# A change to a kernel

A Trainium2 kernel in raw Bass. Each change is traced through the code before it is run; then its result is given, and at the end why.

## The inputs

From the reference program:

~~~python
D_MODEL = 1024
BATCH = 1
SEQ = 512
DEPTH = 2
NSA_HEADS = 8
NSA_GROUPS = 2
NSA_HPG = NSA_HEADS // NSA_GROUPS
NSA_DK = 64
NSA_DV = 64
CMP_BLOCK = 32
CMP_STRIDE = 16
SLC_BLOCK = 64
N_SELECT = 16
WINDOW = 512
MLA_HEADS = 8
MLA_NOPE = 64
MLA_ROPE = 32
MLA_V = 64
MLA_Q_RANK = 384
MLA_KV_RANK = 256
ROPE_THETA = 10000.0
D_FF = 2816
N_MOD = 9
Q_BLOCK = 128
NORM_EPS = 1e-6
IN_SPLITS = (
    NSA_HEADS * NSA_DK,
    NSA_GROUPS * NSA_DK,
    NSA_GROUPS * NSA_DV,
    NSA_GROUPS * NSA_DK,
    NSA_GROUPS * NSA_DV,
    NSA_GROUPS * NSA_DK,
    NSA_GROUPS * NSA_DV,
    3 * NSA_HEADS,
    MLA_Q_RANK,
    MLA_KV_RANK,
    MLA_ROPE,
    2 * D_MODEL,
)
IN_TOTAL = sum(IN_SPLITS)
DEPTH_2 = 1
N_BRANCH = 4
BRANCH_WIDTH = 512
ML_HEADS = 4
ML_DK = 128
ML_DV = 128
FX_HEADS = 4
FX_DH = 128
LRU_WIDTH = 512
LRU_BLOCKS = 8
LRU_BLOCK = 64
CONV_WIDTH = 4
LRU_C = 8.0
GLA_HEADS = 4
GLA_DK = 64
GLA_DV = 128
GLA_RANK = 16
GLA_TAU = 16.0
D_FF_2 = 4 * D_MODEL
CHUNK = 64
def setup_inputs(seed=0):
    out = dict(first_inputs(seed))
    for name, value in second_inputs(seed + 1).items():
        if name != "x":
            out[name + "_2"] = value
    return out
def setup_inputs(seed=0):
    import zlib
    import numpy as np
    out = dict(_drawn_inputs(seed))
    spreads = {}
    factors = {'mla_q_norm': 8.0, 'mla_kv_norm': 3.878, 'fx_qnorm_g_2': 2.933, 'fx_knorm_g_2': 2.751}
    for name, (base, spread) in spreads.items():
        noise = np.random.default_rng([zlib.crc32(name.encode()), seed]).standard_normal(out[name].shape)
        drawn = base * np.exp(spread * noise) if base else spread * noise
        out[name] = __import__('jax').numpy.asarray(drawn.astype(out[name].dtype))
    for name, factor in factors.items():
        out[name] = (out[name] * factor).astype(out[name].dtype)
    return out
~~~

## The kernel

This version passes the check below. Parts that the changes do not touch are left out, as marked.

~~~python
S = 512
DM = 1024
FF1 = 22
FF2 = 32
NRAW = 5
NW = 3
AHEAD = 2
CHUNK_FF = 11
def chunks(n, step):
    return [(a, min(step, n - a)) for a in range(0, n, step)]
def plan():
    t, side = [], []
# ... lines 13 to 17 left out
    def pair(n0, c0, n1, c1):
        t.append((n0, 0, 8, c0 * 128, 128, True))
        t.append((n1, 0, 8, c1 * 128, 128, True))
    def ffn(g, u, d, nf, ahead=False):
        for a, n in chunks(nf, CHUNK_FF):
            for j in range(a, a + n):
                if ahead and j < 4:
# ... lines 25 to 33 stand in the diff
                        fm(u, 8, j)
            for m in range(8):
                for k0, nk in chunks(n, 8):
# ... lines 37 to 84 left out
        for m in range(8):
            fm("zg", 8, 8 * n + m)
    def merge(n):
# ... lines 88 to 94 stand in the diff
    merge(0)
    for c in range(8):
        fm("zfx", 8, c)
# ... lines 98 to 115 left out
def columns():
    at, n = {}, 0
# ... lines 118 to 123 left out
        at[name] = (n, w)
        n += w
    return at, n
class Signal:
    def __init__(self, sem):
        self.sem, self.n, self.at, self.counted = sem, 0, {}, False
    def up(self, *keys, frees=None):
        self.n += 1
        for k in keys + ((("free", frees),) if frees else ()):
            if self.counted:
                assert self.at[k] >= self.n, k
            else:
                self.at[k] = self.n
        return self.sem, 1
    def mark(self, key):
        assert not self.counted or self.at[key] == self.n, key
        self.at[key] = self.n
    def now(self):
        return self.sem, self.n
    def __getitem__(self, key):
        return self.sem, self.at[key] if self.counted else 0
# ... lines 145 to 147 left out
    def wait_ge(self, sem, n):
        if self.seen.get(sem.name, 0) < n:
            self.seen[sem.name] = n
            if self.eng is not None:
                self.eng.wait_ge(sem, n)
# ... lines 153 to 161 left out
    def get(self, name, k0, c0):
        t = self.todo[self.i]
        assert (t[0], t[1], t[3]) == (name, k0, c0), (t, name, k0, c0)
        self.i += 1
        return self.i - 1
class Clock:
    def __init__(self, n):
        self.n, self.m, self.k, self.done = n, 0, 0, []
    def step(self):
        at = (self.m, self.k)
# ... lines 172 to 186 left out
def program(nc, A, OUT):
# ... lines 188 to 191 left out
    MUL, ADD, SUB, MAX, MIN = ALU.mult, ALU.add, ALU.subtract, ALU.max, ALU.min
    todo = plan()
    cols, ncol = columns()
    slot, before, split = {}, {}, [i for i, t in enumerate(todo) if t[5]]
# ... lines 196 to 201 left out
    def sb(ctx, name, shape, dt=F32):
        return ctx.enter_context(nc.sbuf_tensor(f"s_{name}", shape, dt))
    ps = [top.enter_context(nc.psum_tensor(f"ps{i}", [128, 512], F32)) for i in range(8)]
    cst = sb(top, "cst", [128, ncol])
    x = sb(top, "x", [128, 8, 512])
    raw = [sb(top, f"raw{i}", [128, 1024]) for i in range(NRAW)]
    wh = [sb(top, f"wh{i}", [128, 1024], F32R) for i in range(NW)]
    wl = [sb(top, f"wl{i}", [128, 1024], F32R) for i in range(NW)]
    uh = sb(top, "uh", [128, 8, 512], F32R)
    ul = sb(top, "ul", [128, 8, 512], F32R)
    acc = sb(top, "acc", [128, 512])
    tmp = [sb(top, f"tmp{i}", [128, 512]) for i in range(4)]
    mod = sb(top, "mod", [128, 144])
    small = sb(top, "small", [128, 96])
    with ExitStack() as c:
# ... lines 217 to 219 left out
        more = sb(c, "more", [128, 512])
# ... lines 221 to 246 left out
    with ExitStack() as c:
        merged = sb(c, "merged", [128, 8, 512])
        bh, bl = sb(c, "bh", [128, 4, 512], F32R), sb(c, "bl", [128, 4, 512], F32R)
        sg = sb(c, "sg", [128, 8, 512])
        bgh = sb(c, "bgh", [128, 32])
# ... lines 252 to 257 stand in the diff
            lcol = sb(d, "lcol", [128, 4, 4])
            lv = sb(d, "lv", [128, 4, 512])
            lE = [sb(d, f"lE{i}", [128, 512]) for i in range(4)]
        with ExitStack() as d:
# ... lines 262 to 285 left out
    def col(name, i=0, n=1):
        a, w = cols[name]
        assert i + n <= w
        return cst[:, a + i:a + i + n]
# ... lines 290 to 310 left out
    def sem(name):
        return top.enter_context(nc.semaphore(name))
# ... lines 313 to 317 left out
    s_pe, s_act, s_dve, s_pool = (Signal(sem(n)) for n in ("pe_done", "act_done", "dve_done", "pool_done"))
# ... lines 319 to 325 left out
    bank_of = {}
    def bank(g):
        return ps[bank_of[g]]
# ... lines 329 to 334 left out
    def tensor_engine(pe, TE):
        tiles = Tiles(todo)
        ring = [list(range(8)), 0]
        in_bank, gate_now = {}, {}
        def take(g, b=None):
            if b is None:
                b = ring[0][ring[1] % len(ring[0])]
                ring[1] += 1
            last = in_bank.get(b)
            in_bank[b] = g
            bank_of[g] = b
            if last is not None:
                for s in (s_act, s_dve):
                    if ("free", last) in s.at:
                        pe.wait_ge(*s["free", last])
            return ps[b]
        def get(name, k0, c0):
            i = tiles.get(name, k0, c0)
            if todo[i][5]:
                pe.wait_ge(*s_lo["lo", i])
            else:
                pe.wait_ge(*landed(i))
            return i
# ... lines 358 to 361 left out
        def three(o, i, k, h, l, first, last):
            TE.matmul(o, w_hi(i, k), h, start=first, stop=False)
            TE.matmul(o, w_lo(i, k), h, start=False, stop=False)
            return TE.matmul(o, w_hi(i, k), l, start=False, stop=last)
        def fm(g, name, nk, c, h, l, key, k0=0, r0=0):
            o = take(g)
            for a, n in chunks(nk, 8):
                i = get(name, k0 + a, c * 128)
                for j in range(n):
                    k = a + j
                    pe.wait_ge(*s_dve[(*key, r0 + k)])
# ... lines 373 to 375 left out
        def fm_pair(g0, n0, c0, g1, n1, c1, key):
            i0, i1 = get(n0, 0, c0 * 128), get(n1, 0, c1 * 128)
            o0, o1 = take(g0), take(g1)
            for k in range(8):
                pe.wait_ge(*s_dve[(*key, k)])
                a = three(o0[:, :], i0, k, uh[:, k, :], ul[:, k, :], k == 0, k == 7)
# ... lines 382 to 387 stand in the diff
                i = get(name, k0, 0)
                for b in range(4):
                    o = os[b][:, 0:w]
                    for j in range(n):
                        k = k0 + j
                        pe.wait_ge(*s_dve[(*key, k)])
# ... lines 394 to 399 left out
        def sums(o, at, ap):
            for b in range(4):
                ins = TE.matmul(o[:, at + b:at + b + 1], ap[:, sl(b)], ones[:, 0:1], start=True, stop=True)
            return ins
        def row(g, dg):
            o = take(g)
            for b in range(4):
# ... lines 407 to 412 stand in the diff
                pe.wait_ge(*wait)
                sums(o, 0, ap).then_inc(*s_pe.up(("ps", ("ms", st, j))))
            row(("r", st), dg)
        def ffn(st, first=False):
            _, g, u, d, nf = stages[st]
            tiles.side = list(ADA.get(st, []))
            if first:
                four = [(x_, st, j) for j in range(4) for x_ in "gu"]
                os = []
                for k in range(8):
# ... lines 423 to 426 left out
                    for n, f in enumerate(four):
                        c = 4 * (n % 2) + n // 2
                        if k == 0:
                            os.append(take(f))
                        h, lo = wh[slot[i]][:, sl(c)], wl[slot[i]][:, sl(c)]
                        TE.matmul(os[n][:], h, uh[:, k, :], start=k == 0, stop=False)
                        TE.matmul(os[n][:], lo, uh[:, k, :], start=False, stop=False)
                        ins = TE.matmul(os[n][:], h, ul[:, k, :], start=False, stop=k == 7)
                        if n == 7 or k == 7:
                            ins.then_inc(*s_pe.up(*([("w", i)] if n == 7 else []), *([("ps", f)] if k == 7 else [])))
            for a0, n in chunks(nf, CHUNK_FF):
# ... lines 438 to 446 stand in the diff
                for m in range(8):
                    fm(("d", st, a0, m), d, n, m, fh, fl, ("h", st), a0, a0)
# ... lines 449 to 451 left out
        def tail(st):
            return [(acc, s_pool["sq", st]), (tmp[1], s_act["tail", st])]
# ... lines 454 to 462 left out
        def mix(l):
# ... lines 464 to 473 left out
            for j16 in range(2):
                t = [get(f"c1{n}{l}", 0, j16 * 1024) for n in "kv"]
                for jj in range(16):
                    j = 16 * j16 + jj
                    for i in range(2):
                        pe.wait_ge(*s_dve["kv", st, i])
                        src = kv[i][j16].rearrange("p (n s) -> p n s", s=16)[:, j16:j16 + 31, jj]
                        for g in range(2):
                            gs = slice(64 * g, 64 * g + 64)
                            ins = TE.matmul(o[g][32 * i:32 * i + 31, 0:64], src[gs], raw[t[i] % NRAW][gs, 64 * jj:64 * jj + 64], start=j == 0, stop=j == 31)
                            if jj == 15 and i == 1:
                                ins.then_inc(*s_pe.up(*([("raw", t[0]), ("raw", t[1])] if g else []), *([("ps", ("c1", st, g))] if j16 else [])))
# ... lines 486 to 496 left out
            TE.matmul(o[:, 128:256], mq[:, 7, 160:288], raw[i % NRAW][:, 128:256], start=True, stop=True).then_inc(*s_pe.up(("raw", i), ("ps", ("c2", st))))
# ... lines 498 to 541 left out
            for t in range(len(pairs) + 3):
# ... lines 543 to 568 left out
                if 0 <= t - 3 < len(pairs):
# ... lines 570 to 578 left out
                    for j in range(i + 1):
                        for g in range(2):
                            pe.wait_ge(*s_act["pt", (st, n + g)])
                            at = 128 * br + 64 * g if kind == "nsa" else 128 * h + 64 * g
                            v = (vt if kind == "nsa" else mv)[:, j, at:at + 64]
                            ins = TE.matmul(o[g], v, mT[(n + g) % 4][:, sl(j)], start=kind == "mla" and j == 0, stop=j == i and (kind == "mla" or br == 1))
                            if j == i:
                                last = g == 1 and i == 3 and (kind == "mla" or br == 1)
                                ins.then_inc(*s_pe.up(("pv", (st, n + g)), *([("ps", both)] if last else [])))
# ... lines 588 to 590 left out
            ring[1] = 4
            for m in range(8):
                for x_, h_, l_ in (("A", oAh, oAl), ("B", oBh, oBl)):
                    fm(("w" + x_, st, m), f"w{x_.lower()}{l}", 4, m, h_, l_, ("o" + x_, st))
# ... lines 595 to 600 stand in the diff
            if k == 0:
                gate_now["at"] = (take(g, b), get("zg", 0, 128 * (8 * c.n + m)))
            o, i = gate_now["at"]
            three(o[:, :], i, 2 * k, uh[:, 2 * k, :], ul[:, 2 * k, :], k == 0, False)
            ins = three(o[:, :], i, 2 * k + 1, uh[:, 2 * k + 1, :], ul[:, 2 * k + 1, :], False, k == 3)
# ... lines 606 to 613 left out
        def head_norm(br, sq, c):
# ... lines 615 to 621 left out
            for h in range(4):
                row(("hr", br, h), tmp[h])
            fill(c, -c.k % 4)
            fill(c, 4)
        def merge(n, c):
            while c.m < 8:
                fill(c, 1)
            s_pe.mark(("before merge", n))
            for m in range(8):
# ... lines 631 to 640 stand in the diff
            o = take(("acol",))
            pe.wait_ge(*s_dve["ai"])
            for j in range(4):
                ins = TE.transpose(o[:, 4 * j:4 * j + 4], lai[:, sl(j)], ident[0:4, 0:4])
            ins.then_inc(*s_pe.up(("ps", ("acol",))))
            for h in range(4):
                sel = col("sel", 128 * h, 128)[0:4, :]
                mb, eb = take(("mb", h)), take(("eb", h))
# ... lines 649 to 652 left out
                for j in range(4):
                    n = 512 - 128 * j
                    o = take(("mS", h, j))
                    pe.wait_ge(*s_act["lqk", 7])
                    TE.matmul(o[:, 0:n], lqk[:, 4 + h, sl(j)], lqk[:, h, 128 * j:512], start=True, stop=True).then_inc(*s_pe.up(("ps", ("mS", h, j))))
# ... lines 658 to 788 left out
        for k in range(4):
            pe.wait_ge(*s_dve["sq0 pair", k])
            ins = sums(o, 4 * k, uf(2 * k + 1))
        ins.then_inc(*s_pe.up(("ps", ("ms", "f10", 0))))
        row(("r", "f10"), tmp[3])
        for l in range(2):
            if l:
                norm("f11", tail("f11"), tmp[2])
            ffn(f"f1{l}", l == 0)
            norm(f"m{l}", tail(f"m{l}"), tmp[2])
# ... lines 799 to 819 stand in the diff
        rounded = [0]
        def get(name, k0, c0, ahead=AHEAD):
            i = tiles.get(name, k0, c0)
            while rounded[0] <= min(i + ahead, len(todo) - 1):
                t = rounded[0]
                rounded[0] += 1
                if todo[t][5]:
                    n = todo[t][2] * todo[t][4]
                    act.wait_ge(*landed(t))
                    if before[t] is not None:
                        act.wait_ge(*s_pe["w", before[t]])
                    SC.activation(wh[slot[t]][:, 0:n], raw[t % NRAW][:, 0:n], ACT.Copy).then_inc(*s_hi.up(("hi", t)))
            return i
# ... lines 833 to 843 left out
        def fm_pair(n0, c0, n1, c1):
            get(n0, 0, c0 * 128)
            get(n1, 0, c1 * 128, 1)
# ... lines 847 to 852 stand in the diff
        def apply(st, n, dst, shift=None, before_k=None):
            for k in range(n):
                if before_k:
                    before_k(k)
                act.wait_ge(*s_dve["ap", st, k])
                if shift is None:
                    SC.activation(dst[:, k, :], tmp[k % 4][:], ACT.Copy).then_inc(*s_act.up(("uh", st, k)))
                else:
                    SC.activation(dst[:, k, :], tmp[k % 4][:], ACT.Identity, bias=shift(k), scale=1.0).then_inc(*s_act.up(("uh", st, k)))
        def square(st, m, dst):
# ... lines 863 to 868 stand in the diff
        def ffn(st, after, first=False):
            _, g, u, d, nf = stages[st]
            tiles.side = list(ADA.get(st, []))
# ... lines 872 to 881 stand in the diff
                        act.wait_ge(*s_dve["h", st, jj - 4])
                    SC.activation(s[:], bank(("g", st, jj))[:], ACT.Silu if u else ACT.Relu).then_inc(*s_act.up(("gate", st, jj), frees=("g", st, jj)))
                    if u and jj and not (first and jj < 4):
                        fm(u, 8, jj, 0, st)
                    act.wait_ge(*s_dve["prod", st, jj])
                    if a0:
                        act.wait_ge(*s_pe["ps", ("d", st, a0 - CHUNK_FF, 7)])
                    SC.activation(fh[:, j, :], s[:], ACT.Copy).then_inc(*s_act.up(("hh", st, jj)))
                for m in range(8):
                    fm(d, n, m, a0, st)
                    if a0 + n == nf and st == "f21":
                        act.wait_ge(*s_dve["x", after, m])
                        if m == 0:
                            SC.activation(more[:], x[:, 0, :], ACT.Square, scale=col("fin")).then_inc(*s_act.up(("fin", 0)))
                        elif m < 7:
# ... lines 897 to 907 stand in the diff
            act.wait_ge(*s_pe["end", st])
            act.wait_ge(*s_dve["end", st])
            act.wait_ge(*s_pool["end", st])
        def exps(st, n, u, P, F):
# ... lines 912 to 914 left out
            SC.activation(p[:, 0:L], p[:, 0:L], ACT.Exp, bias=few(F, n, 0), scale=-1.0, accum_out=few(F, n, 1)).then_inc(*s_act.up(("e", (st, n))))
# ... lines 916 to 921 left out
        def mix(l):
# ... lines 923 to 950 left out
            SC.activation(v31(pc), v31(pc), ACT.Exp, scale=-1.0).then_inc(*s_act.up(("pc", st)))
# ... lines 952 to 954 left out
            for b in range(4):
                act.wait_ge(*s_pe["ps", (("inT", st), b)])
                SC.activation(vt[:, b, :], bank((("inT", st), b))[:, 0:256], ACT.Copy).then_inc(*s_act.up(("vt", st)))
                SC.activation(gt[:, b, :], bank((("inT", st), b))[:, 256:280], ACT.Tanh, scale=0.5).then_inc(*s_act.up(("gt", st), frees=(("inT", st), b)))
# ... lines 959 to 1026 left out
        def feature(g, name, i, dst, bias, key, func=ACT.Identity, scale=1.0):
# ... lines 1028 to 1030 left out
        def log_sigmoid(t, src, wait, key):
# ... lines 1032 to 1036 left out
            SC.activation(t, t, ACT.Ln, bias=1.0).then_inc(*s_act.up((key, "ln")))
        def settle(c):
            for m in c.settled():
# ... lines 1040 to 1044 left out
                SC.activation(sg[:, m, :], bank(g)[:], ACT.Tanh, bias=bgh[:, i:i + 1], scale=0.5).then_inc(*s_act.up(g, frees=g))
# ... lines 1046 to 1069 left out
        def merge(n, c):
# ... lines 1071 to 1076 left out
            for m in range(8):
                fm(f"br{n}", 4, m)
                if n == 3:
                    act.wait_ge(*s_dve["merged", 3, m])
                    SC.activation(uh[:, m, :], merged[:, m, :], ACT.Copy).then_inc(*s_act.up(("muh", m)))
# ... lines 1082 to 1084 left out
            act.wait_ge(*s_dve["end", sec])
            act.wait_ge(*s_pool["end", sec])
        def final(k):
# ... lines 1088 to 1097 stand in the diff
                for k in {2: (0, 1), 3: (2, 3), 4: (4, 5), 5: (6, 7)}.get(i, ()):
                    final(k)
            fm("zml", 8, 8)
            act.wait_ge(*s_pe["ps", ("ml", 8)])
            SC.activation(rows[:], bank(("ml", 8))[:], ACT.Identity, bias=col("bml", 8)).then_inc(*s_act.up("rows"))
            bi = cst[64:68, cols["bml"][0] + 8:cols["bml"][0] + 9]
            SC.activation(lai[:], bank(("ml", 8))[64:68, :], ACT.Identity, bias=bi).then_inc(*s_act.up("lai", frees=("ml", 8)))
            log_sigmoid(tmp[0][:], rows[:], s_act["rows"], "ls")
            for i in range(4):
                fm("zml", 8, 9 + i)
# ... lines 1108 to 1113 stand in the diff
                act.wait_ge(*s_pe["ps", ("eb", h)])
                if h > 1:
                    act.wait_ge(*s_dve["hv", h - 2])
                SC.activation(d0[:], bank(("eb", h))[:], ACT.Exp, scale=-1.0).then_inc(*s_act.up(("me", h), frees=("eb", h)))
                for j in range(4):
# ... lines 1119 to 1123 left out
                    SC.activation(lE[j][:, 0:n], bank(("mb", h))[:, 128 * j:512], ACT.Exp, bias=lcol[:, j, h:h + 1], scale=-1.0).then_inc(
# ... lines 1125 to 1129 left out
            barrier("ml")
# ... lines 1131 to 1164 left out
            SC.activation(rbd[:], raw[i % NRAW][:], ACT.Copy).then_inc(*s_act.up("rbd", ("raw", i)))
# ... lines 1166 to 1177 left out
            for i in range(4):
# ... lines 1179 to 1181 left out
                SC.activation(rR[:, i, :], bank(("ga", i))[:], ACT.Tanh, bias=rhb[:, i:i + 1], scale=0.5).then_inc(*s_act.up(("rR", i), frees=("ga", i)))
                act.wait_ge(*s_pe["ps", ("gx", i)])
                SC.activation(rI[:, i, :], bank(("gx", i))[:], ACT.Tanh, bias=rhb[:, 4 + i:5 + i], scale=0.5).then_inc(*s_act.up(("rI", i), frees=("gx", i)))
                fill(c)
                act.wait_ge(*s_dve["rlog", i])
                SC.activation(rT[:, i, :], rR[:, i, :], ACT.Tanh, scale=-1.0).then_inc(*s_act.up(("rT", i)))
# ... lines 1188 to 1200 left out
            for j in range(2):
                act.wait_ge(*s_pe["ps", ("la", j)])
                SC.activation(ggg[:, 1 + j, :], bank(("la", j))[:], ACT.Identity, bias=col("gba", j)).then_inc(*s_act.up(("la", j), frees=("la", j)))
# ... lines 1204 to 1206 left out
            for i in range(2):
# ... lines 1208 to 1210 left out
                act.wait_ge(*s_dve["kd raw", i])
# ... lines 1212 to 1214 left out
                SC.activation(gE[:, i, :], bc, ACT.Exp, scale=-1.0).then_inc(*s_act.up(("gEn", i)))
            for i in range(4):
                feature(("gl", 4 + i), "zgla", 4 + i, tmp[i][:], col("bgla", 4 + i), ("gs", i))
                act.wait_ge(*s_act.now())
                SC.activation(ggg[:, i, :], tmp[i][:], ACT.Tanh, scale=0.5).then_inc(*s_act.up(("gg", i)))
            tokens("zglaT")
            c = Clock(3)
            for i in range(2):
                act.wait_ge(*s_dve["gk", i])
                copy(("kT", i), gE[:, i, :], bank(("kT", i))[:], ("kdT", i))
            fill(c)
            fill(c, 2)
            for h in range(4):
                fill(c)
                copy(("go", h), ghs[:, h, :], bank(("go", h))[:], ("ghs", h))
            head_norm(3, ghs, c)
            barrier("gl")
# ... lines 1232 to 1238 stand in the diff
        for k in range(0, 8, 2):
            act.wait_ge(*s_x_at(k))
            SC.activation(uf(k), x[:, k, :], ACT.Square).then_inc(*s_act.up(("sq0", k)))
# ... lines 1242 to 1251 left out
        apply("f10", 8, uh, lambda k: mod[:, q0 + k:q0 + k + 1], rest)
        for l in range(2):
            if l:
                norm("f11")
            ffn(f"f1{l}", f"m{l}", l == 0)
            norm(f"m{l}")
            mix(l)
# ... lines 1259 to 1268 stand in the diff
        rest = [0]
        def get(name, k0, c0, ahead=AHEAD):
            i = tiles.get(name, k0, c0)
            while rest[0] <= min(i + ahead, len(todo) - 1):
                t = rest[0]
                rest[0] += 1
                if todo[t][5]:
                    n, w = todo[t][2] * todo[t][4], slot[t]
                    dve.wait_ge(*s_hi["hi", t])
                    V.tensor_tensor(wl[w][:, 0:n], raw[t % NRAW][:, 0:n], wh[w][:, 0:n].bitcast(F32), SUB).then_inc(*s_lo.up(("lo", t)))
            return i
        def ada(st, l, g, k, ahead=AHEAD):
# ... lines 1281 to 1285 left out
            V.tensor_tensor_reduce(raw[i % NRAW][:], raw[i % NRAW][:], crow[:], 1.0, 0.0, MUL, ADD, mod[:, o:o + 1]).then_inc(*s_dve.up(("raw", i)))
            dve.wait_ge(*s_dve.now())
            dve.wait_ge(*CONST)
            V.tensor_scalar(mod[:, o:o + 1], mod[:, o:o + 1], col(f"bada{l}", 8 * g + k), v, ADD, op).then_inc(*s_dve.up(("mod", l, g, k)))
# ... lines 1290 to 1297 left out
        def fm_pair(n0, c0, n1, c1):
            get(n0, 0, c0 * 128)
            get(n1, 0, c1 * 128, 1)
# ... lines 1301 to 1306 stand in the diff
        def diag(g, dg, at):
            for b in range(4):
                V.tensor_scalar(dg[:, sl(b)], ident, small[:, at + b:at + b + 1], None, MUL).then_inc(*s_dve.up(("diag", g, b)))
        def mean(g, at, n, div, eps, key):
            dve.wait_ge(*s_pe["ps", g])
            V.tensor_scalar(small[:, at:at + n], bank(g)[:, at:at + n], 1.0 / div, eps, MUL, ADD).then_inc(*s_dve.up(key, frees=g))
        def more_mean(g, at, div, key):
            dve.wait_ge(*s_pe["ps", g])
            dve.wait_ge(*s_dve.now())
            V.scalar_tensor_tensor(small[:, at:at + 4], bank(g)[:, 0:4], 1.0 / div, small[:, at:at + 4], MUL, ADD).then_inc(*s_dve.up(key, frees=g))
        def norm(st, parts, dg):
            mean(("ms", st, 0), 0, 4, DM, 1e-6, ("mean", st))
            for j in range(1, parts):
# ... lines 1320 to 1326 stand in the diff
                else:
                    dve.wait_ge(*s_act["uh", st, k])
                    V.scalar_tensor_tensor(dst_l[:, k, :], tmp[k % 4][:], shift(k), dst_h[:, k, :].bitcast(F32), ADD, SUB).then_inc(*s_dve.up((*key, k)))
            for k in range(n + 1):
                if k < n:
                    if before_k:
                        before_k(k)
                    dve.wait_ge(*s_pe["ps", g])
# ... lines 1335 to 1341 stand in the diff
                elif after_k:
                    continue
                if k > 0 and not after_k:
                    rest_of(k - 1)
        def modulated(st, *more_args):
            q = MOD[st]
            apply(st, ("u", st), x, 8, ("r", st), uh, ul, lambda k: mod[:, q + 8 + k:q + 9 + k], lambda k: mod[:, q + k:q + k + 1], *more_args)
        def update(g, m, gate, key):
            dve.wait_ge(*s_pe["ps", g])
            if gate is None:
                V.tensor_tensor(x[:, m, :], bank(g)[:], x[:, m, :], ADD).then_inc(*s_dve.up(key, frees=g))
            else:
                V.scalar_tensor_tensor(x[:, m, :], bank(g)[:], gate, x[:, m, :], MUL, ADD).then_inc(*s_dve.up(key, frees=g))
        def ffn(st, after, first=False):
            _, g, u, d, nf = stages[st]
            tiles.side = list(ADA.get(st, []))
# ... lines 1358 to 1367 stand in the diff
                            fm(u, 8, jj, 0, st)
                        dve.wait_ge(*s_pe["ps", ("u", st, jj)])
                        dve.wait_ge(*s_act["gate", st, jj])
# ... lines 1371 to 1382 stand in the diff
            dve.wait_ge(*s_pe["end", st])
            dve.wait_ge(*s_act["end", st])
            dve.wait_ge(*s_pool["end", st])
        def soft(st, n, bias, P, F):
            L = bias.shape[-1]
# ... lines 1388 to 1390 left out
            V.tensor_tensor_reduce(P[n % 4][:, 0:L], bank(("S", (st, n)))[:, 0:L], bias, 1.0, 3.0e38, ADD, MIN, few(F, n, 0)).then_inc(
# ... lines 1392 to 1404 left out
        def mix(l):
# ... lines 1406 to 1506 left out
            for t in range(len(pairs) + 1):
# ... lines 1508 to 1510 left out
                if t < len(pairs):
                    kind, h, i, br = pairs[t]
                    L = 128 * i + 128
                    for g in range(2):
                        n = 2 * t + g
                        if kind == "nsa":
                            dve.wait_ge(*s_pool["slope", st, h, g])
                            bias = slope[2 * (h % 2) + g][:, 384 - 128 * i:512]
                        else:
                            dve.wait_ge(*table(f"mask {st}"))
                            bias = mmask[:, 384 - 128 * i:512]
# ... lines 1522 to 1589 left out
        def head_norm(br, hs, gain, gate, c):
# ... lines 1591 to 1599 left out
            for h in range(5):
                if h < 4:
# ... lines 1602 to 1605 left out
                    V.scalar_tensor_tensor(hs[:, h, :], hs[:, h, :], col(gain, h), gate[:, h, :], MUL, MUL).then_inc(*s_dve.up(("hn", br, h)))
# ... lines 1607 to 1633 left out
        def log_sigmoid(t, src, key):
            dve.wait_ge(*s_act[key, "ln"])
            V.scalar_tensor_tensor(t, src, 0.0, t, MIN, SUB).then_inc(*s_dve.up((key, "log")))
            dve.wait_ge(*s_dve.now())
# ... lines 1638 to 1645 stand in the diff
            for i in range(4):
                fm("zml", 8, 9 + i)
                g = ("ml", 9 + i)
                dve.wait_ge(*s_pe["ps", g])
                V.tensor_scalar(lmo[:, i, :], bank(g)[:], col("bml", 9 + i), None, ADD).then_inc(*s_dve.up(("lmo raw", i), frees=g))
# ... lines 1651 to 1656 left out
            V.tensor_tensor(lai[:], lai[:], ffx[0:4, :], SUB).then_inc(*s_dve.up("ai"))
# ... lines 1658 to 1663 left out
            for h in range(4):
# ... lines 1665 to 1678 left out
                V.tensor_tensor(lqk[:, h, :], bank(("nb", h))[:], d1[:], MUL).then_inc(*s_dve.up(("hv", h), frees=("nb", h)))
            head_norm(0, lqk, "mlg", lmo, c)
            barrier("ml")
            merge(0, c)
            V.tensor_scalar(xgs[:], col("fq"), -(128.0 ** -0.5), None, MUL).then_inc(*s_dve.up("xgs"))
# ... lines 1684 to 1742 left out
            for i in range(4):
                fm("zlru", 8, i)
                src = rR[:, i % 2, :]
# ... lines 1746 to 1801 left out
            for i in range(2):
                bc, kd = ghs[:, i, :], ghs[:, 2 + i, :]
                dve.wait_ge(*s_dve["bc", i])
                V.tensor_tensor(b64(kd), b64(bc)[:, :, 63:64].broadcast_to([128, 8, 64]), b64(bc), SUB).then_inc(*s_dve.up(("kd raw", i)))
# ... lines 1806 to 1839 left out
            barrier("gl")
            merge(3, c)
            for m in range(8):
# ... lines 1843 to 1848 stand in the diff
            V.tensor_tensor(uf(k), x[:, k, :], x[:, k, :], MUL).then_inc(*s_dve.up(("sq0", k)))
            dve.wait_ge(*s_dve.now())
            dve.wait_ge(*s_act["sq0", k - 1])
            V.tensor_tensor(uf(k), uf(k), uf(k - 1), ADD).then_inc(*s_dve.up(("sq0 pair", k // 2)))
        ada("f10", 0, 1, 0, 0)
        dve.wait_ge(*s_pe["ps", ("ms", "f10", 0)])
        V.reduce_sum(small[:, 0:4], bank(("ms", "f10", 0))[:, 0:16].rearrange("p (k b) -> p b k", b=4), AX.X).then_inc(
            *s_dve.up(("sum", "f10"), frees=("ms", "f10", 0)))
        dve.wait_ge(*s_dve.now())
        V.tensor_scalar(small[:, 0:4], small[:, 0:4], 1.0 / DM, 1e-6, MUL, ADD).then_inc(*s_dve.up(("mean", "f10")))
# ... lines 1859 to 1866 left out
        for l in range(2):
            if l:
                norm("f11", 2, tmp[2])
            modulated(f"f1{l}", None if l else later, None if l else split)
            ffn(f"f1{l}", f"m{l}", l == 0)
            norm(f"m{l}", 2, tmp[2])
            modulated(f"m{l}")
# ... lines 1874 to 1879 stand in the diff
        more_mean(("fs", 1), 0, DM, ("mean", "s"))
        more_mean(("fs", 2), 4, DM, ("mean", "fin", 2))
        dve.wait_ge(*s_pool["rstd", "s"])
        V.tensor_tensor(small[:, 4:8], small[:, 4:8], small[:, 32:36], MUL).then_inc(*s_dve.up(("fin", 0)))
        dve.wait_ge(*s_dve.now())
# ... lines 1885 to 1901 stand in the diff
            pool.wait_ge(*wait)
            half = col("half", 0, 4)
            for j in range(n // 4):
                a = at + 4 * j
                PO.tensor_tensor(small[:, 32 + a:36 + a], small[:, a:a + 4], half, ALU.pow).then_inc(*s_pool.up(("rstd", key)))
        def squares(st, fin=False):
            for m in range(7):
                pool.wait_ge(*s_dve["x", st, m])
                if m == 0:
                    PO.tensor_tensor(acc[:], x[:, 0, :], x[:, 0, :], MUL).then_inc(*s_pool.up(("sq", st, 0)))
# ... lines 1912 to 1915 left out
                PO.tensor_tensor(acc[:], acc[:], t[:], ADD).then_inc(*s_pool.up(("sq", st, m), ("sq", st)))
                if fin:
                    pool.wait_ge(*s_act["fin", m])
                    PO.tensor_tensor(more[:], more[:], tmp[2 + m % 2][:], ADD).then_inc(*s_pool.up(("fin", m), "sq fin"))
# ... lines 1920 to 1924 left out
        def mix(l):
# ... lines 1926 to 1932 left out
            for i in range(3):
                pool.wait_ge(*s_act["dn", st, i])
                if i == 0:
                    PO.tensor_tensor(acc[:], cq[:, 0, :], cq[:, 0, :], MUL).then_inc(*s_pool.up(("cq", st, 0)))
# ... lines 1937 to 1940 left out
                PO.tensor_tensor(acc[:], acc[:], t[:], ADD).then_inc(*s_pool.up(("cq", st, i)))
# ... lines 1942 to 2005 left out
    def sync_engine(sp, SY):
        at = [0, 0]
# ... lines 2008 to 2010 left out
        def upto(name, more=7):
            while at[0] < min(starts[name] + more if name else len(todo), len(todo)):
                i = at[0]
                name_, k0, nk, c0, w, parts = todo[i]
                n, off, last = nk * w, at[1], i - NRAW
# ... lines 2016 to 2112 left out
def arrange(x):
# ... lines 2114 to 2149 left out
    at, pieces, bias = 0, {}, {}
# ... lines 2151 to 2224 left out
~~~

## The check

Each version is built for the chip and then run in the instruction-level simulator with its race detector on. The run must end, and the outputs must be finite and agree with the reference within bounds. A version can fail by a data race, a semaphore race, a deadlock, NaN or inf, wrong values, a read of memory that it has not written, or a refusal by the build. The simulator fills memory that was never written with NaN and refuses most reads of bytes that still belong to an earlier tile. The race detector takes semaphore waits and drains, with what follows from them, as order. Queue order serves between TensorE's matmuls and transposes, except in the row-tile case below; on another engine it does not order a compute instruction's write after an earlier compute instruction's read, whatever the distance. It also counts as data races, when nothing orders them, two engines on one PSUM bank and 32-partition quadrant, reads included; two matmuls from different row tiles of one tiling mode into one bank and quadrant; and two Pool instructions in which different Q7 cores both read or both write the same 16 partitions, the cores being counted from each operand's start partition. A wait on an engine's compute instruction covers its earlier compute instructions. Most reads of SBUF or PSUM bytes last written under another tensor's name are refused, padding included.

## Change 1, to the kernel above

~~~diff
--- before.py
+++ after.py
@@ -25,9 +25,9 @@
                     continue
                 if j == 0 and u:
                     pair(g, 0, u, 0)
-                elif j < 2 and not u:
-                    if j == 0:
-                        pair(g, 0, g, 1)
+                elif j < 4 and not u:
+                    if j % 2 == 0:
+                        pair(g, j, g, j + 1)
                 else:
                     fm(g, 8, j)
                     if u:
@@ -88,7 +88,8 @@
         for m in range(8):
             fm(f"br{n}", 4, m)
     pair("zml", 0, "zml", 1)
-    for c in range(2, 13):
+    pair("zml", 2, "zml", 3)
+    for c in range(4, 13):
         fm("zml", 8, c)
     tokens("zmlT")
     gates(0)
@@ -252,6 +253,8 @@
         ffx = sb(c, "ffx", [128, 512])
         rows = sb(c, "rows", [128, 512])
         with ExitStack() as d:
+            gxh, gxl = sb(d, "gxh", [128, 8, 512], F32R), sb(d, "gxl", [128, 8, 512], F32R)
+        with ExitStack() as d:
             lqk = sb(d, "lqk", [128, 8, 512])
             lmo = sb(d, "lmo", [128, 4, 512])
             lai, lmx, lfm = (sb(d, n, [4, 512]) for n in ("lai", "lmx", "lfm"))
@@ -382,6 +385,16 @@
                 b = three(o1[:, :], i1, k, uh[:, k, :], ul[:, k, :], k == 0, k == 7)
             a.then_inc(*s_pe.up(("w", i0), ("ps", g0)))
             b.then_inc(*s_pe.up(("w", i1), ("ps", g1)))
+        def raw_pair(st, g0, g1, name, between):
+            i0, i1 = get(name, 0, 0), get(name, 0, 128)
+            o0, o1 = take(g0), take(g1)
+            for k in range(8):
+                between.get(k, lambda: None)()
+                pe.wait_ge(*s_dve["gx", st, k])
+                a = three(o0[:, :], i0, k, gxh[:, k, :], gxl[:, k, :], k == 0, k == 7)
+                b = three(o1[:, :], i1, k, gxh[:, k, :], gxl[:, k, :], k == 0, k == 7)
+            a.then_inc(*s_pe.up(("w", i0), ("ps", g0)))
+            b.then_inc(*s_pe.up(("w", i1), ("ps", g1)))
         def tm(g, name, nk, w, per, h, l, key):
             os = [take((g, b)) for b in range(4)]
             for k0, n in chunks(nk, per):
@@ -407,6 +420,11 @@
                 pe.wait_ge(*s_dve["diag", g, b])
                 ins = TE.matmul(o[:, sl(b)], ones, dg[:, sl(b)], start=True, stop=True)
             ins.then_inc(*s_pe.up(("ps", g)))
+        def norm_sums(st, parts):
+            for j, (ap, wait) in enumerate(parts):
+                o = take(("ms", st, j))
+                pe.wait_ge(*wait)
+                sums(o, 0, ap).then_inc(*s_pe.up(("ps", ("ms", st, j))))
         def norm(st, parts, dg):
             for j, (ap, wait) in enumerate(parts):
                 o = take(("ms", st, j))
@@ -438,9 +456,13 @@
                 for jj in range(a0, a0 + n):
                     if first and jj < 4:
                         continue
-                    if jj == 0:
-                        fm_pair(("g", st, 0), g, 0, ("u", st, 0) if u else ("g", st, 1), u or g, 0 if u else 1, ("u", st))
-                    elif u or jj > 1:
+                    if jj == 0 and not u:
+                        raw_pair(st, ("g", st, 0), ("g", st, 1), g, {2: lambda: norm_sums(st, tail(st)), 4: lambda: row(("r", st), tmp[2])})
+                    elif jj == 0:
+                        fm_pair(("g", st, 0), g, 0, ("u", st, 0), u, 0, ("u", st))
+                    elif jj == 2 and not u:
+                        fm_pair(("g", st, 2), g, 2, ("g", st, 3), g, 3, ("u", st))
+                    elif u or jj > 3:
                         fm(("g", st, jj), g, 8, jj, uh, ul, ("u", st))
                         if u:
                             fm(("u", st, jj), u, 8, jj, uh, ul, ("u", st))
@@ -595,6 +617,21 @@
             for m in range(8):
                 fm(("wo", st, m), f"wo{l}", 8, m, yh, yl, ("y", st))
             s_pe.mark(("end", st))
+        def final_sums():
+            o = take(("fs", 0))
+            pe.wait_ge(*s_pool["sq", "s"])
+            sums(o, 0, acc)
+            pe.wait_ge(*s_pool["sq fin"])
+            sums(o, 4, more).then_inc(*s_pe.up(("ps", ("fs", 0))))
+            o = take(("fs", 1))
+            pe.wait_ge(*s_act["tail", "s"])
+            sums(o, 0, tmp[1]).then_inc(*s_pe.up(("ps", ("fs", 1))))
+            o = take(("fs", 2))
+            pe.wait_ge(*s_act["tail fin"])
+            sums(o, 0, tmp[3]).then_inc(*s_pe.up(("ps", ("fs", 2))))
+        def final_rows():
+            row(("r1",), tmp[2])
+            row(("r", "s"), tmp[0])
         def gate(c, b):
             m, k = c.step()
             g = ("zg", c.n, m)
@@ -631,10 +668,11 @@
                 fm(("br", n, m), f"br{n}", 4, m, bh, bl, ("y", n))
         def second():
             u = ("u", "s")
-            ring[:] = [list(range(6)), 0]
+            raw_pair("s", ("ml", 0), ("ml", 1), "zml", {2: final_sums, 6: final_rows})
+            ring[:] = [list(range(6)), (bank_of["r", "s"] + 1) % 8 % 6]
             pe.wait_ge(*SEL)
-            fm_pair(("ml", 0), "zml", 0, ("ml", 1), "zml", 1, u)
-            for i in range(2, 13):
+            fm_pair(("ml", 2), "zml", 2, ("ml", 3), "zml", 3, u)
+            for i in range(4, 13):
                 fm(("ml", i), "zml", 8, i, uh, ul, u)
             tokens("zmlT", u)
             c = Clock(0)
@@ -799,21 +837,7 @@
             mix(l)
             norm(f"f2{l}", tail(f"f2{l}"), tmp[2])
             ffn(f"f2{l}")
-        o = take(("fs", 0))
-        pe.wait_ge(*s_pool["sq", "s"])
-        sums(o, 0, acc)
-        pe.wait_ge(*s_pool["sq fin"])
-        sums(o, 4, more).then_inc(*s_pe.up(("ps", ("fs", 0))))
-        o = take(("fs", 1))
-        pe.wait_ge(*s_act["tail", "s"])
-        sums(o, 0, tmp[1]).then_inc(*s_pe.up(("ps", ("fs", 1))))
-        o = take(("fs", 2))
-        pe.wait_ge(*s_act["tail fin"])
-        sums(o, 0, tmp[3]).then_inc(*s_pe.up(("ps", ("fs", 2))))
-        row(("r1",), tmp[2])
-        row(("r", "s"), tmp[0])
         second()
-        norm("up", tail("up"), tmp[2])
         ffn("up")
     def scalar_engine(act, SC):
         tiles = Tiles(todo)
@@ -847,6 +871,12 @@
         def tm(name, nk, per):
             for k0, n in chunks(nk, per):
                 get(name, k0, 0)
+        def two_pairs(name):
+            def at(k):
+                if k == 4:
+                    fm_pair(name, 0, name, 1)
+                    fm_pair(name, 2, name, 3)
+            return at
         def copy(g, dst, src, key, scale=1.0):
             act.wait_ge(*s_pe["ps", g])
             SC.activation(dst, src, ACT.Copy, scale=scale).then_inc(*s_act.up(key, frees=g))
@@ -863,6 +893,8 @@
             act.wait_ge(*s_dve["x", st, m])
             act.wait_ge(*s_pool["sq", st, 5])
             SC.activation(dst[:], x[:, m, :], ACT.Square).then_inc(*s_act.up(("tail", st)))
+        def gained(st, m, gain):
+            SC.activation(gxh[:, m, :], x[:, m, :], ACT.Identity, bias=0.0, scale=gain(m)).then_inc(*s_act.up(("gx", st, m)))
         def norm(st):
             q = MOD[st]
             apply(st, 8, uh, lambda k: mod[:, q + k:q + k + 1])
@@ -872,10 +904,10 @@
             for a0, n in chunks(nf, CHUNK_FF):
                 for j in range(n):
                     jj = a0 + j
-                    s = tmp[jj % 4]
-                    if jj == 0 and not first:
-                        fm_pair(g, 0, u or g, 0 if u else 1)
-                    elif (u or jj > 1) and not (first and jj < 4):
+                    s = tmp[jj % 4] if u or jj > 1 else (acc, more)[jj]
+                    if jj == 0 and u and not first:
+                        fm_pair(g, 0, u, 0)
+                    elif (u or jj > 3) and not (first and jj < 4):
                         fm(g, 8, jj, 0, st)
                     act.wait_ge(*s_pe["ps", ("g", st, jj)])
                     if jj > 3:
@@ -897,11 +929,15 @@
                             if m > 2:
                                 act.wait_ge(*s_pool["fin", m - 2])
                             SC.activation(tmp[2 + m % 2][:], x[:, m, :], ACT.Square, scale=col("fin", m)).then_inc(*s_act.up(("fin", m)))
+                        if m < 7:
+                            act.wait_ge(*s_dve["fn"])
+                            gained("s", m, lambda k: small[:, 64 + k:65 + k])
             if after:
                 square(after, 7, tmp[1])
             if st == "f21":
                 act.wait_ge(*s_pool["fin", 5])
                 SC.activation(tmp[3][:], x[:, 7, :], ACT.Square, scale=col("fin", 7)).then_inc(*s_act.up("tail fin"))
+                gained("s", 7, lambda k: small[:, 64 + k:65 + k])
             while tiles.side:
                 side(st)
             s_act.mark(("end", st))
@@ -1088,10 +1124,13 @@
             act.wait_ge(*s_dve["u", "s", 7])
             SC.activation(x[:, k, :], x[:, k, :], ACT.Identity, bias=0.0, scale=col("fin", k)).then_inc(*s_act.up(("fx", k)))
         def second():
-            act.wait_ge(*s_dve["bgh"])
-            fm_pair("zml", 0, "zml", 1)
-            for i in range(8):
-                if i > 1:
+            for i in range(2):
+                copy(("ml", i), lqk[:, i, :], bank(("ml", i))[:], ("ml raw", i))
+            for i in range(2):
+                act.wait_ge(*s_dve["ml", i])
+                SC.activation(lqk[:, i, :], lqk[:, i, :], ACT.Identity, bias=col("bml", i)).then_inc(*s_act.up(("lqk", i)))
+            for i in range(2, 8):
+                if i > 3:
                     fm("zml", 8, i)
                 act.wait_ge(*s_pe["ps", ("ml", i)])
                 SC.activation(lqk[:, i, :], bank(("ml", i))[:], ACT.Identity, bias=col("bml", i)).then_inc(*s_act.up(("lqk", i), frees=("ml", i)))
@@ -1108,6 +1147,7 @@
                 act.wait_ge(*s_dve["lmo raw", i])
                 SC.activation(lmo[:, i, :], lmo[:, i, :], ACT.Tanh, scale=0.5).then_inc(*s_act.up(("lmo", i)))
             tokens("zmlT")
+            act.wait_ge(*s_dve["bgh"])
             c = Clock(0)
             for h in range(4):
                 d0, d1 = tmp[2 * (h % 2)], tmp[2 * (h % 2) + 1]
@@ -1232,7 +1272,11 @@
             merge(3, c)
             for m in range(8):
                 fm("wo2", 8, m)
+                if m < 7:
+                    act.wait_ge(*s_dve["x", "up", m])
+                    gained("up", m, lambda k: col("n2", k))
             square("up", 7, tmp[1])
+            gained("up", 7, lambda k: col("n2", k))
             barrier("s")
         act.wait_ge(*table("crow f10"))
         SC.activation(crow[:], crow[:], ACT.Silu).then_inc(*s_act.up(("crow", "f10")))
@@ -1259,10 +1303,10 @@
             norm(f"f2{l}")
             ffn(f"f2{l}", "f11" if l == 0 else "s")
         act.wait_ge(*s_dve["fn"])
-        apply("s", 8, uh)
+        apply("s", 8, uh, None, two_pairs("zml"))
         copy(("r1",), acc[:], bank(("r1",))[:], "rowcopy")
         second()
-        apply("up", 8, uh)
+        apply("up", 8, uh, None, two_pairs("up2"))
         ffn("up", None)
     def vector_engine(dve, V):
         tiles = Tiles(todo)
@@ -1301,6 +1345,12 @@
         def tm(name, nk, per):
             for k0, n in chunks(nk, per):
                 get(name, k0, 0)
+        def two_pairs(name):
+            def at(k):
+                if k == 4:
+                    fm_pair(name, 0, name, 1)
+                    fm_pair(name, 2, name, 3)
+            return at
         def low(dst, src, hi, wait, key):
             dve.wait_ge(*wait)
             V.tensor_tensor(dst, src, hi.bitcast(F32), SUB).then_inc(*s_dve.up(key))
@@ -1320,7 +1370,10 @@
                 more_mean(("ms", st, j), 0, DM, ("mean", st))
             dve.wait_ge(*s_pool["rstd", st])
             diag(("r", st), dg, 32)
-        def apply(st, key, src, n, g, dst_h, dst_l, scale, shift=None, before_k=None, after_k=None):
+        def gained(st, m, gain):
+            dve.wait_ge(*s_act["gx", st, m])
+            V.scalar_tensor_tensor(gxl[:, m, :], x[:, m, :], gain(m), gxh[:, m, :].bitcast(F32), MUL, SUB).then_inc(*s_dve.up(("gx", st, m)))
+        def apply(st, key, src, n, g, dst_h, dst_l, scale, shift=None, before_k=None, after_k=None, last=True):
             def rest_of(k):
                 if shift is None:
                     low(dst_l[:, k, :], tmp[k % 4][:], dst_h[:, k, :], s_act["uh", st, k], (*key, k))
@@ -1335,7 +1388,7 @@
                     if after_k and k:
                         dve.wait_ge(*s_act["row", st])
                     V.scalar_tensor_tensor(tmp[k % 4][:], src[:, k, :], scale(k), more[:] if after_k and k else bank(g)[:], MUL, MUL).then_inc(
-                        *s_dve.up(("ap", st, k), frees=g if k == (0 if after_k else n - 1) else None))
+                        *s_dve.up(("ap", st, k), frees=g if last and k == (0 if after_k else n - 1) else None))
                     if after_k:
                         after_k(k)
                         rest_of(k)
@@ -1358,10 +1411,10 @@
             for a0, n in chunks(nf, CHUNK_FF):
                 for j in range(n):
                     jj = a0 + j
-                    s = tmp[jj % 4]
-                    if jj == 0 and not first:
-                        fm_pair(g, 0, u or g, 0 if u else 1)
-                    elif (u or jj > 1) and not (first and jj < 4):
+                    s = tmp[jj % 4] if u or jj > 1 else (acc, more)[jj]
+                    if jj == 0 and u and not first:
+                        fm_pair(g, 0, u, 0)
+                    elif (u or jj > 3) and not (first and jj < 4):
                         fm(g, 8, jj, 0, st)
                     if u:
                         if jj and not (first and jj < 4):
@@ -1371,12 +1424,19 @@
                         V.tensor_tensor(s[:], s[:], bank(("u", st, jj))[:], MUL).then_inc(*s_dve.up(("prod", st, jj), frees=("u", st, jj)))
                     else:
                         dve.wait_ge(*s_act["gate", st, jj])
+                        if jj < 2:
+                            V.tensor_tensor(s[:], s[:], bank(("r", st))[:], MUL).then_inc(*s_dve.up(("normed", st, jj), frees=("r", st) if jj else None))
+                            dve.wait_ge(*s_dve["normed", st, jj])
                         V.tensor_tensor(s[:], s[:], s[:], MUL).then_inc(*s_dve.up(("prod", st, jj)))
                     low(fl[:, j, :], s[:], fh[:, j, :], s_act["hh", st, jj], ("h", st, jj))
                 for m in range(8):
                     fm(d, n, m, a0, st)
                     gate = mod[:, MOD[st] + 16 + m:MOD[st] + 17 + m] if st in MOD else None
                     update(("d", st, a0, m), m, gate, ("x", after if a0 + n == nf else (st, a0), m))
+                    if st == "f21" and a0 + n == nf:
+                        for k in (m - 1,) if m < 7 else (6, 7):
+                            if k >= 0:
+                                gained("s", k, lambda k: small[:, 64 + k:65 + k])
             while tiles.side:
                 side(st)
             s_dve.mark(("end", st))
@@ -1638,8 +1698,7 @@
         def second():
             u = ("u", "s")
             V.tensor_scalar(bgh[:], col("bg", 0, 32), 0.5, None, MUL).then_inc(*s_dve.up("bgh"))
-            fm_pair("zml", 0, "zml", 1)
-            for i in range(2, 9):
+            for i in range(4, 9):
                 fm("zml", 8, i)
             log_sigmoid(tmp[0][:], rows[:], "ls")
             V.tensor_tensor_scan(ffx[:], tmp[0][:], tmp[0][:], 0.0, ADD, ALU.bypass).then_inc(*s_dve.up("ffx"))
@@ -1843,6 +1902,9 @@
                 fm("wo2", 8, m)
                 dve.wait_ge(*s_pool["fx", m])
                 update(("wo", "s", m), m, None, ("x", "up", m))
+                for k in (m - 1,) if m < 7 else (6, 7):
+                    if k >= 0:
+                        gained("up", k, lambda k: col("n2", k))
             barrier("s")
         for k in range(1, 8, 2):
             dve.wait_ge(*s_x_at(k))
@@ -1874,6 +1936,9 @@
             mix(l)
             norm(f"f2{l}", 2, tmp[2])
             modulated(f"f2{l}")
+            if l:
+                V.tensor_tensor(small[:, 64:72], col("fin", 0, 8), col("n1", 0, 8), MUL).then_inc(*s_dve.up("fn"))
+                dve.wait_ge(*s_dve["fn"])
             ffn(f"f2{l}", "f11" if l == 0 else "s")
         mean(("fs", 0), 0, 4, DM, 1e-6, ("mean", "fin", 0))
         V.tensor_scalar(small[:, 4:8], bank(("fs", 0))[:, 4:8], 1.0 / DM, 0.0, MUL, ADD).then_inc(*s_dve.up(("mean", "fin", 1), frees=("fs", 0)))
@@ -1885,17 +1950,19 @@
         V.tensor_tensor(small[:, 4:8], small[:, 4:8], small[:, 32:36], MUL).then_inc(*s_dve.up(("fin", 1)))
         dve.wait_ge(*s_dve.now())
         V.tensor_scalar(small[:, 4:8], small[:, 4:8], 1e-6, None, ADD).then_inc(*s_dve.up(("fin", 2)))
-        V.tensor_tensor(small[:, 64:72], col("fin", 0, 8), col("n1", 0, 8), MUL).then_inc(*s_dve.up("fn"))
         diag(("r1",), tmp[2], 32)
         dve.wait_ge(*s_pool["rstd", "fin"])
         V.tensor_tensor(small[:, 36:40], small[:, 36:40], small[:, 32:36], MUL).then_inc(*s_dve.up(("fin", 3)))
         dve.wait_ge(*s_dve.now())
         diag(("r", "s"), tmp[0], 36)
         dve.wait_ge(*s_dve["fn"])
-        apply("s", ("u", "s"), x, 8, ("r", "s"), uh, ul, lambda k: small[:, 64 + k:65 + k])
+        apply("s", ("u", "s"), x, 8, ("r", "s"), uh, ul, lambda k: small[:, 64 + k:65 + k], None, two_pairs("zml"), last=False)
+        for i in range(2):
+            dve.wait_ge(*s_act["ml raw", i])
+            V.tensor_tensor(lqk[:, i, :], lqk[:, i, :], bank(("r", "s"))[:], MUL).then_inc(*s_dve.up(("ml", i), frees=("r", "s") if i else None))
         second()
         norm("up", 2, tmp[2])
-        apply("up", ("u", "up"), x, 8, ("r", "up"), uh, ul, lambda k: col("n2", k))
+        apply("up", ("u", "up"), x, 8, ("r", "up"), uh, ul, lambda k: col("n2", k), None, two_pairs("up2"), last=False)
         ffn("up", None)
     def pool_engine(pool, PO):
         def rstd(key, wait, at, n):
~~~

### Trace

1. The diff, in order.
- Plan: without an `u` matrix, columns 0..3 become `pair(g,0,g,1)` and `pair(g,2,g,3)`; `zml` 2 and 3 become a pair.
- SBUF: `gxh`, `gxl`, F32R [128,8,512], in their own nested scope after `ffx` and `rows`, so they share bytes with `lqk`, `lmo`, `lai` and the later sections' scratch.
- PE: `raw_pair`, `norm_sums`, `final_sums`, `final_rows`; `ffn` without `u`; the six-bank ring's start; `norm("up")` and the old final block go.
- ACT: `two_pairs`, `gained`; `s` becomes `acc` or `more` for jj 0 and 1; ml 0 and 1 are copied raw; the `bgh` wait moves later.
- DVE: the same, with `last=False`, the `normed` multiply, `("ml",i)`, and `fn` earlier.

2. Plan order. `up2` needs tiles 0,1,2,3,4... ACT and DVE take 0..3 in `two_pairs` at k==4, then `fm` for `jj > 3`. PE takes 0,1 in `raw_pair`, 2,3 at `jj == 2`, then the rest. For `zml`, `two_pairs` takes 0..3; ACT continues at `i > 3`, DVE at `range(4, 9)`, PE at `range(4, 13)`. The assert in `Tiles.get` holds.

3. Space. Offsets in the second scope: merged 0..16K, bh and bl to 32K, sg to 48K, bgh 128 bytes, ffx and rows to 52K+128. `gxh` ends at 68K+128, `gxl` at 84K+128. The lqk scope already reaches 52K+128 plus 16+8+6+8+8K and more, about 98K. The peak does not grow.

4. Does `gxh`, written during f21, hit live `fh`, `fl`, `more` or `crow`? Two 11x512 fp32 tiles take 44K, `more` 2K, a 1024-wide `crow` 4K: 50K, below 52K+128. Lines 217 to 219, which would fix their places, are left out, so this count is only consistent with safety. Mix scratch may lie there, but the mix ended before f21.

5. Are weights ready for `raw_pair("s")`? PE needs `lo` of zml0 and zml1 before `final_sums`, and DVE waits on `("fs",0)` right after f21. DVE's last f21 get is the final `d` tile L; `AHEAD` 2 rounds L+1 and L+2, which are zml0 and zml1. L+2 reuses slot L-1, freed when PE finishes that tile. No cycle if f21 has no side tiles after it (the ADA table is left out). For `up`, `fm("wo2", 8, 7)` likewise rounds up2 0 and 1.

6. `two_pairs` at k=4. get(zml0) rounds zml2 (slot of L). get(zml2) rounds zml3 and zml4, whose slots are freed by zml0 and zml1, that is, by the end of `raw_pair`. Does `raw_pair` need apply? It needs gx 0..7 (f21 loop) and the diags for r1 and (r,s), all issued by DVE before `apply("s")`. ACT reaches k=4 after ap 0..3, which DVE issued before its own k=4. DVE then waits on `hi`, for which ACT needs PE and the landed raw tile. It terminates. In `up`, PE's row needs `norm("up")`, before apply, so the same holds.

7. f21 loop. ACT at m waits `("x","s",m)`, then `fn`, then writes gxh[m]. DVE at m updates m, then runs `gained` m-1. At m=0 none; m=3: gxh[2]; m=7: 6 and 7. ACT's gx 7 follows `square`, which waits x 7, and `("fin",5)`; DVE has published update 7 before gained 6. No loop. The same holds in `wo2`.

8. DVE `gained` reads x[m] that DVE itself wrote. The Trainium skill's VectorE page says the DRAIN does not make a same-engine read-after-write safe. Here DVE waits `s_act["gx", st, m]`, and ACT waited for the update's completion, so the chain orders it. `small[:,64:72]` has its own `wait_ge(*s_dve["fn"])` before `ffn`. `final(k)` overwriting x after ACT's gained read is ordered through DVE's gx wait and `("u","s",7)`.

9. Aliasing of lqk with gxh. ACT's copy into lqk[:,0] waits `("ps",("ml",0))`, put on `a` at k=7. Only `b` at k=7 is still to run; it reads gxh[7] and gxl[7], not gxh[0]. lqk[:,1] waits for `b`. DVE's reads of gxh precede PE's gx waits. lmo and lai come later. In the `up` phase gxh is written after `barrier("gl")`, with the gl scratch finished; merge works outside that scratch as far as printed.

10. Banks. From ring position b: ml0, ml1, fs0, fs1, fs2, r1, (r,s): seven different banks. Starts in different banks do not clear the open ml groups' bits; the Trainium skill's PSUM page limits the clear to one bank and its written quadrants. The ring then restarts at (b+7)%8%6; any reused bank waits for its free key. ml0 and ml1 are freed by `copy`, r1 by the row copy, (r,s) by DVE's second multiply, none behind a later PE instruction. `last=False` removes the early free. For `up`, g0, g1, ms0, ms1, r take five banks; r is freed at normed 1.

11. `s = acc` and `more`. ACT writes acc after ps g0; PE read acc at k=2 in the same ordered queue, and Pool's writes preceded that. `more` is fully written by ACT before DVE reads it; its second-scope neighbours ended at `barrier("s")`. jj=2 writes tmp[2] after ps g2, which needs all eight `u` keys, so apply's readers are done. DVE waits `normed` before squaring, and `hh` before low.

12. tmp in "s". tmp[1] and tmp[3] feed `fs`; tmp[2] and tmp[0] hold the diags. Apply overwrites them only after ps (r,s), the last PE reader. For `up`, tmp[1] and tmp[2] are also read before the row's signal.

13. Moved `bgh` wait. Its user is `settle`, reached through `fill` after `Clock(0)`; the wait now stands just before that. The ACT writes ahead of it go to lqk, rows, lmo, lai and tmp, guarded by PE or DVE keys.

14. Operands and values. ACT takes scale as a [128,1] pointer and rounds to F32R; DVE has x and gxh in SBUF from partition 0. The multiplies with `bank(("r",...))` have one PSUM input. relu(raw)·r equals relu(raw·r) since r is positive, then the square. For ml, raw·r then `bias=col("bml", i)` gives the old value. The gain is fin·n1 or n2, as in apply.

15. Weighing. No fault follows from printed lines. The riskiest access is ACT's gxh write during f21, supported by the 52K+128 offset but not fully visible; next is lqk over gxh, closed by `("ps",("ml",0))`. The forecast is a pass.

Verdict before the run: it passes the check (chance of passing: 82 in 100).

### Result

The version passed the check. It also gave the right result on a Trainium2 chip.

## Why change 1 passed

A near version deadlocked:

~~~text
DeadlockException: Deadlock detected!
simulate(): machine quiescent with 41 timeline(s) still parked — deadlock:
  core 0 I-1290: parked on SemWait { wait: SyncWait { sync_type: semaphore, id: 109, ant_name: Some("weights_lo"), wait_mode: sem_ge_imm, wait_value: Some(450), wait_reg: None }, receive_overhead_ns: 0 }
  core 0 I-13877: parked on SemWait { wait: SyncWait { sync_type: semaphore, id: 111, ant_name: Some("act_done"), wait_mode: sem_ge_imm, wait_value: Some(823), wait_reg: None }, receive_overhead_ns: 12 }
[cut]
~~~

From that version to this one:

~~~diff
--- before.py
+++ after.py
@@ -1125,5 +1125,4 @@
             SC.activation(x[:, k, :], x[:, k, :], ACT.Identity, bias=0.0, scale=col("fin", k)).then_inc(*s_act.up(("fx", k)))
         def second():
-            act.wait_ge(*s_dve["bgh"])
             for i in range(2):
                 copy(("ml", i), lqk[:, i, :], bank(("ml", i))[:], ("ml raw", i))
@@ -1149,4 +1148,5 @@
                 SC.activation(lmo[:, i, :], lmo[:, i, :], ACT.Tanh, scale=0.5).then_inc(*s_act.up(("lmo", i)))
             tokens("zmlT")
+            act.wait_ge(*s_dve["bgh"])
             c = Clock(0)
             for h in range(4):
~~~

The easiest place to break is the handover after `apply("s", ...)`. The vector engine now runs `dve.wait_ge(*s_act["ml raw", i])` for `i` 0 and 1, multiplies by the row, and only then enters its `second()`, whose first instruction increments `"bgh"`. The scalar engine makes `("ml raw", i)` with the two `copy` calls at the top of its own `second()`.

In the near version `act.wait_ge(*s_dve["bgh"])` stands above those copies. The scalar engine waits for `"bgh"`, and the vector engine waits for `"ml raw"` before it can issue `"bgh"`: a cycle. I-13877, parked on `act_done` at 823, is likely the tensor engine's wait for the bank of `ml` 0, which the first of those copies frees. I-1290, on `weights_lo` at 450, is likely the sync engine, which waits to reuse a raw slot for a low weight part that the stopped vector engine never writes.

Here the wait stands after `tokens("zmlT")`, before `c = Clock(0)`. Both copies are issued ahead of it, so the vector engine gets through and writes `bgh`. The wait still precedes its reader, the `Tanh` with `bias=bgh[:, i:i + 1]` in `settle`.

The kernel before the change could hold the early wait because the vector engine then waited for no `"ml raw"` before `"bgh"`. The rule comes from the code: an engine must issue what its peer awaits before it waits for what that peer issues afterwards.

The trace in hindsight. The forecast was right, but no step names the cycle that the near version hit. Step 13 checks that the moved wait still precedes its user; it never asks what the vector engine needs before it issues `"bgh"`, which is `"ml raw"`. Step 10 comes closest, with the banks of `ml` 0 and 1 freed by `copy`. Recounted against the code, one statement is false: step 13 lists the ACT writes ahead of the moved wait as lqk, rows, lmo, lai and tmp, but `final(k)` also writes x there, and `get` writes the `wh` slots. Those writes have their own waits, on `("u", "s", 7)` for x and on `s_pe["w", before[t]]` for a reused slot, so the slip does not change the verdict. Step 4 rested on a guessed layout for left-out lines, and step 5 on the left-out ADA table; the pass, in the simulator and on the chip, settles that neither broke this version.

To carry over. When a change makes one engine wait for another engine's result ahead of a signal it used to give at once, check each peer wait for that signal: the peer must issue the awaited result before it.
